# Output projection: the two column groups that fold the first attention half into their seven-product scheme move from the last two to the first two, with new step lengths, split times, residual fetches and weight-part placement

A Trainium2 kernel in Tile, reviewed for correctness before it was run.

## The reference

~~~python
import jax
import jax.numpy as jnp
from jax import lax
import numpy as np
D_MODEL = 2048
BATCH = 1
SEQ = 512
DEPTH = 1
CONV_WIDTH = D_MODEL // 2
CONV_KERNEL = 31
ATTN_WIDTH = D_MODEL - CONV_WIDTH
N_HEADS = 16
HEAD_DIM = ATTN_WIDTH // N_HEADS
MIX_WIDTH = CONV_WIDTH + ATTN_WIDTH
DILATED_PATTERNS = ((128, 1), (512, 4), (2048, 16))
SPLITS = (CONV_WIDTH, CONV_WIDTH, CONV_WIDTH, ATTN_WIDTH, ATTN_WIDTH, ATTN_WIDTH, ATTN_WIDTH)
IN_WIDTH = sum(SPLITS)
SPLIT_POINTS = tuple(int(i) for i in np.cumsum(SPLITS)[:-1])
RMS_EPS = 1e-6
LN_EPS = 1e-5
MASK_VALUE = -1e30
kernel_name = "hybrid_conformer_conv_dilated_attn"
def rms_norm(x, g):
    xf = x.astype(jnp.float32)
    y = xf * lax.rsqrt(jnp.mean(xf * xf, axis=-1, keepdims=True) + RMS_EPS)
    return (y * g.astype(jnp.float32)).astype(x.dtype)
def layer_norm(x, g, b):
    xf = x.astype(jnp.float32)
    mu = jnp.mean(xf, axis=-1, keepdims=True)
    var = jnp.mean(jnp.square(xf - mu), axis=-1, keepdims=True)
    y = (xf - mu) * lax.rsqrt(var + LN_EPS)
    return (y * g.astype(jnp.float32) + b.astype(jnp.float32)).astype(x.dtype)
def causal_depthwise_conv(u, w, b):
    k, c = w.shape
    y = lax.conv_general_dilated(
        u, w[:, None, :].astype(u.dtype), window_strides=(1,),
        padding=[(k - 1, 0)], dimension_numbers=("NWC", "WIO", "NWC"),
        feature_group_count=c)
    return y + b.astype(u.dtype)
def dilated_window_attention(q, k, v, window, dilation):
    b, s, h, dh = q.shape
    nb = window // dilation
    sub_len = -(-s // dilation)
    n_blk = -(-sub_len // nb)
    s_pad = n_blk * nb * dilation
    pad = ((0, 0), (0, s_pad - s), (0, 0), (0, 0))
    def to_blocks(t):
        return jnp.pad(t, pad).reshape(b, n_blk, nb, dilation, h, dh)
    def with_prev(t):
        prev = jnp.concatenate([jnp.zeros_like(t[:, :1]), t[:, :-1]], axis=1)
        return jnp.concatenate([prev, t], axis=2)
    qb = to_blocks(q)
    kb = with_prev(to_blocks(k))
    vb = with_prev(to_blocks(v))
    scores = jnp.einsum("bnqrhd,bnkrhd->bnrhqk", qb, kb,
                        preferred_element_type=jnp.float32) * (dh ** -0.5)
    qi = jnp.arange(nb)[:, None]
    ki = jnp.arange(2 * nb)[None, :]
    delta = nb + qi - ki
    band = (delta >= 0) & (delta <= nb)
    valid = band[None] & ((jnp.arange(n_blk)[:, None, None] > 0) | (ki[None] >= nb))
    scores = jnp.where(valid[None, :, None, None], scores, MASK_VALUE)
    m = jnp.max(scores, axis=-1, keepdims=True)
    p = jnp.exp(scores - m)
    l = jnp.sum(p, axis=-1)
    o = jnp.einsum("bnrhqk,bnkrhd->bnqrhd", p.astype(v.dtype), vb,
                   preferred_element_type=jnp.float32)
    o = o / jnp.transpose(l, (0, 1, 4, 2, 3))[..., None]
    lse = jnp.transpose(m[..., 0] + jnp.log(l), (0, 1, 4, 2, 3))
    o = o.reshape(b, s_pad, h, dh)[:, :s]
    lse = lse.reshape(b, s_pad, h)[:, :s]
    return o, lse
def dilated_attention_mixture(q, k, v):
    outs, lses = [], []
    for window, dilation in DILATED_PATTERNS:
        o, lse = dilated_window_attention(q, k, v, window, dilation)
        outs.append(o)
        lses.append(lse)
    w = jax.nn.softmax(jnp.stack(lses, axis=0), axis=0)
    return jnp.einsum("pbsh,pbshd->bshd", w, jnp.stack(outs, axis=0))
def hybrid_layer(x, norm_g, w_in, conv_w, conv_b, conv_norm_g, conv_norm_b,
                 conv_pw_w, conv_pw_b, q_norm_g, k_norm_g, w_out):
    bsz, s, _ = x.shape
    h = rms_norm(x, norm_g)
    z = h @ w_in
    a_val, a_glu, a_gate, q, k, v, b_gate = jnp.split(z, SPLIT_POINTS, axis=-1)
    u = a_val * jax.nn.sigmoid(a_glu)
    u = causal_depthwise_conv(u, conv_w, conv_b)
    u = jax.nn.silu(layer_norm(u, conv_norm_g, conv_norm_b))
    u = u @ conv_pw_w + conv_pw_b
    y_a = u * jax.nn.silu(a_gate)
    q = rms_norm(q.reshape(bsz, s, N_HEADS, HEAD_DIM), q_norm_g)
    k = rms_norm(k.reshape(bsz, s, N_HEADS, HEAD_DIM), k_norm_g)
    v = v.reshape(bsz, s, N_HEADS, HEAD_DIM)
    o = dilated_attention_mixture(q, k, v).astype(x.dtype)
    y_b = o.reshape(bsz, s, ATTN_WIDTH) * jax.nn.silu(b_gate)
    y = jnp.concatenate([y_a, y_b], axis=-1) @ w_out
    return x + y
def setup_inputs(seed: int = 0) -> dict:
    key = jax.random.key(seed)
    ks = jax.random.split(key, 13)
    f32 = jnp.float32
    nrm = lambda k, shape, scale: jax.random.normal(k, shape, f32) * scale
    return {
        "x": nrm(ks[0], (BATCH, SEQ, D_MODEL), 1.0),
        "norm_g": 1.0 + nrm(ks[1], (DEPTH, D_MODEL), 0.02),
        "w_in": nrm(ks[2], (DEPTH, D_MODEL, IN_WIDTH), D_MODEL ** -0.5),
        "conv_w": nrm(ks[3], (DEPTH, CONV_KERNEL, CONV_WIDTH), CONV_KERNEL ** -0.5),
        "conv_b": nrm(ks[4], (DEPTH, CONV_WIDTH), 0.01),
        "conv_norm_g": 1.0 + nrm(ks[5], (DEPTH, CONV_WIDTH), 0.02),
        "conv_norm_b": nrm(ks[6], (DEPTH, CONV_WIDTH), 0.01),
        "conv_pw_w": nrm(ks[7], (DEPTH, CONV_WIDTH, CONV_WIDTH), CONV_WIDTH ** -0.5),
        "conv_pw_b": nrm(ks[8], (DEPTH, CONV_WIDTH), 0.01),
        "q_norm_g": 1.0 + nrm(ks[9], (DEPTH, HEAD_DIM), 0.02),
        "k_norm_g": 1.0 + nrm(ks[10], (DEPTH, HEAD_DIM), 0.02),
        "w_out": nrm(ks[11], (DEPTH, MIX_WIDTH, D_MODEL), MIX_WIDTH ** -0.5),
    }
def reference(x, norm_g, w_in, conv_w, conv_b, conv_norm_g, conv_norm_b,
              conv_pw_w, conv_pw_b, q_norm_g, k_norm_g, w_out):
    for i in range(DEPTH):
        x = hybrid_layer(x, norm_g[i], w_in[i], conv_w[i], conv_b[i],
                         conv_norm_g[i], conv_norm_b[i], conv_pw_w[i], conv_pw_b[i],
                         q_norm_g[i], k_norm_g[i], w_out[i])
    return x
_drawn_inputs = setup_inputs
def setup_inputs(seed=0):
    import zlib
    import numpy as np
    out = dict(_drawn_inputs(seed))
    spreads = {}
    factors = {'norm_g': 6.809,
     'conv_b': 36.335,
     'conv_norm_g': 33.959,
     'conv_norm_b': 64.0,
     'conv_pw_b': 52.396,
     'q_norm_g': 8.0,
     'k_norm_g': 8.0}
    for name, (base, spread) in spreads.items():
        noise = np.random.default_rng([zlib.crc32(name.encode()), seed]).standard_normal(out[name].shape)
        drawn = base * np.exp(spread * noise) if base else spread * noise
        out[name] = jnp.asarray(drawn.astype(out[name].dtype))
    for name, factor in factors.items():
        out[name] = (out[name] * factor).astype(out[name].dtype)
    return out
~~~

## The kernel before

This version passed the check below.

Parts that the change does not touch are left out, as marked.

~~~python
import math
from contextlib import ExitStack
import numpy as np
import concourse.bass as bass
import concourse.tile as tile
from concourse import mybir
from concourse._compat import with_exitstack
F32 = mybir.dt.float32
R32 = mybir.dt.float32r
F16 = mybir.dt.float16
BF16 = mybir.dt.bfloat16
I32 = mybir.dt.int32
AF = mybir.ActivationFunctionType
OP = mybir.AluOpType
AX = mybir.AxisListType
P = 128
S = 512
D = 2048
C = 1024
KC = D // P
NT = S // P
TAPS = 31
DH = 64
RING = 8
PARTS = 4
FIRST = 2
SLOTS = 35
LP = 4
H = S // 2
WARM = 9
KU = 4
PERIOD = {0: 32, 1: 32}
PHASE = 2
START = 180
NORM_FROM = 37
PACE = 1230
RMS_EPS = 1e-6
LN_EPS = 1e-5
QK_SHIFT = 10
P_SHIFT = 14
V_SHIFT = 13
G_SHIFT = 8
TOP = 15
GROUPS = [("vg", 0), ("vg", 1), ("vg", 2), ("vg", 3), ("q", 0), ("k", 0), ("v", 0), ("bg", 0), ("q", 1), ("k", 1), ("v", 1),
          ("ag", 0), ("ag", 1), ("bg", 1), ("pw", 0), ("pw", 1)]
JOINED = (2, 3)
GROUPS += [("wb", g) for g in range(4) if g not in JOINED] + [("wa", g) for g in range(4)]
OUT_K = {"wb": (2,), "wa": (3, 0, 1)}
SEVEN = (("vg", 3), ("q", 0), ("v", 0))
LAST_SEVEN = SEVEN[-1]
SUM_FROM = 58
SUM_STEP = 10
PACE_2 = 1480
MEASURE = 12
# ... lines 55 to 71 left out
def layer(ctx: ExitStack, tc: tile.TileContext, xt, w1, w2, w3, g_in, conv_w, conv_b,
          ln_g, ln_b, pw_b, q_g, k_g, table, out):
    nc = tc.nc
    A, G, T = nc.scalar, nc.gpsimd, nc.tensor
    V = Weighed(nc.vector)
    pool = lambda name, bufs, **kw: ctx.enter_context(tc.tile_pool(name=name, bufs=bufs, **kw))
    PS = bass.MemoryType.PSUM
# ... lines 79 to 83 left out
    small = pool("small", 4)
    wide = pool("wide", 8)
    att = pool("att", 4)
    lin_ps = pool("lin_ps", LP, space=PS)
    s_ps = pool("s_ps", 8 - LP, space=PS)
    ctx.enter_context(tc.manual_schedule())
    def slot(name):
        return slots.tile([P, S], F32, name=name, tag="slot")
    def wide_tile(name, shape, dt):
        return wide.tile(shape, dt, name=name, tag="wide")
    def temp(name, dt=F32, shape=None):
        return tmp.tile(shape or [P, S], dt, name=name, tag="tmp")
    def col(name, **kw):
        return small.tile([P, 1], F32, name=name, **kw)
    calendar = {}
    clock = [-1]
    def after(n, fn):
        calendar.setdefault(clock[0] + max(n, 1), []).append(fn)
    ones = const.tile([P, P], F32, name="ones")
    V.memset(ones, 1.0)
    ones16 = const.tile([P, P], BF16, name="ones16")
    V.memset(ones16, 1.0)
    gcol = const.tile([P, KC], F32, name="gcol")
    nc.scalar.dma_start(gcol, g_in)
    A.activation(small.tile([P, 1], F32, name="warm", bufs=1), ones[:, 0:1], AF.Copy)
    cw = const.tile([P, 8, TAPS], F32, name="cw")
    cb = const.tile([P, 8], F32, name="cb")
    lng = const.tile([P, 8], F32, name="lng")
    lnb = const.tile([P, 8], F32, name="lnb")
    pwb = const.tile([P, 8], F32, name="pwb")
    qg = const.tile([P, DH], F32, name="qg")
    kg = const.tile([P, DH], F32, name="kg")
    tab = const.tile([P, S], F32, name="tab")
    wz = const.tile([P, P], F16, name="wz")
    G.memset(wz, 0.0)
    wps = s_ps.tile([P, S], F32, name="ps_s")
    for _ in range(WARM):
        T.matmul(wps, wz, wz[:, None, :].to_broadcast([P, NT, P]), start=True, stop=True)
    half = const.tile([P, 1], F32, name="half")
# ... lines 123 to 125 left out
    ident = const.tile([P, P], F16, name="ident")
# ... lines 127 to 132 left out
    gmax = const.tile([P, 1], F32, name="gmax")
    ginv = const.tile([P, 1], F32, name="ginv")
    gp = qg
    sc = const.tile([P, 1], F32, name="sc")
    nsc = const.tile([P, 1], F32, name="nsc")
# ... lines 138 to 152 left out
    junk = const.tile([P, KU * S], mybir.dt.uint8, name="junk")
# ... lines 154 to 156 left out
    def bound(name, sums, done, top=TOP):
        bufs = 8 if name == "w" else 1
        scale = small.tile([P, 1], F32, name=f"{name}s", bufs=bufs)
        inv = small.tile([P, 1], F32, name=f"{name}i", bufs=bufs)
        n = sums.shape[-1]
        def sum_up():
            ps = s_ps.tile([P, S], F32, name="ps_s")
# ... lines 164 to 173 left out
    gs = const.tile([P, KC], F32, name="gs")
    xinv = const.tile([P, 1], F32, name="xinv")
    def x_consts():
        gsq = small.tile([P, 1], BF16, name="gsq", bufs=1)
# ... lines 178 to 183 left out
    def u_consts():
        usq = small.tile([P, 2], BF16, name="usq", bufs=1)
# ... lines 186 to 202 left out
    def load(i, cuts=(0, KU)):
        if i < len(units):
            w, g, p = units[i][:3]
            raw[i] = raw_pool.tile([P, KU, S], F32, name="wf")
# ... lines 207 to 211 left out
    def measure(i):
        if n_exact <= i < len(units):
# ... lines 214 to 216 left out
            if group not in sums:
                sums[group] = small.tile([P, len(mine)], BF16, name="wsum")
# ... lines 219 to 224 left out
    def exact_hi(n):
        i, k = divmod(n, KU)
        wt = parts[i, k] = part_pool.tile([P, 2, S], R32, name="wr", tag="part")
# ... lines 228 to 236 left out
    def split_hi(i):
        if i < n_plain:
            parts[i] = [part_pool.tile([P, KU, S], F16, name=n, tag="part") for n in ("wh", "wl")]
# ... lines 240 to 248 left out
    def split16(src, scale, name):
        t = slots.tile([P, 2, S], F16, name=name, tag="slot")
# ... lines 251 to 258 left out
    def split_x(k):
# ... lines 260 to 263 left out
        elif k < 8:
            t = att.tile([P, 2, S], R32, name="xr", tag="att")
            h, l = t[:, 0, :], t[:, 1, :]
        else:
            h, l = (slots.tile([P, S], R32, name=n, tag="slot") for n in ("hh", "hl"))
# ... lines 269 to 279 left out
    def norm_x(k):
        t = xn[k] = slot("xn")
        V.scalar_tensor_tensor(t, xraw.pop(k), gs[:, k:k + 1], rrow, op0=OP.mult, op1=OP.mult)
        n = slots.tile([P, 2, S], F16, name="x16", tag="slot")
# ... lines 284 to 287 left out
    def sum_x(j):
# ... lines 289 to 292 left out
        if j % 2 == 0:
            tx_pair[:] = [p.tile([P, 2, 2, 2, H], F16, name="tx", tag=tag) for p, tag in ((wide, "wide"), (att, "att"))]
# ... lines 295 to 308 left out
    rstd = const.tile([P, NT], F32, name="rstd")
    rrow = slot("rrow")
    def token_rsqrt(acc, n, eps, c, row):
        pt = s_ps.tile([P, S], F32, name="ps_s")
# ... lines 313 to 324 left out
        ps = s_ps.tile([P, S], F32, name="ps_s")
# ... lines 326 to 336 left out
    def evac_scale(group):
        if group not in escale:
            other = {"pw": "u", "wa": "yab", "wb": "yb0"}.get(group[0])
            e = escale[group] = small.tile([P, 1], F32, name="esc")
            G.tensor_tensor(e, wscale[group][1], scales[other][1] if other else xinv, op=OP.mult)
        return escale[group]
    def evac_vg(g, m, ps):
# ... lines 344 to 362 left out
        else:
# ... lines 364 to 367 left out
            else:
                V.scalar_tensor_tensor(t, ps, evac_scale(("vg", g)), glu.pop(i), op0=OP.mult, op1=OP.mult)
    def evac_gate(store, group, m, ps):
        if group == ("ag", 0):
            if m % 2 == 0:
# ... lines 373 to 383 left out
    def norm_qk(store, z, sq, n, to):
        ss = small.tile([P, 8], F32, name="ss")
# ... lines 386 to 421 left out
    def begin_v(half_i):
        e = evac_scale(("v", half_i))
        osc = oscale[half_i] = small.tile([P, 1], F32, name="osc", bufs=2)
# ... lines 425 to 434 left out
    def conv():
# ... lines 436 to 462 left out
        mean = s_ps.tile([P, S], F32, name="ps_s")
# ... lines 464 to 487 left out
        c = small.tile([P, NT], F32, name="lncol")
# ... lines 489 to 504 left out
    WIDTH = [P * (i + 1) for i in range(NT)]
    FROM = [sum(WIDTH[:i]) for i in range(NT)]
    ALL = sum(WIDTH)
    def put_y(part, i, y):
        at = i + {"b0": 0, "a": 4, "b1": 12}[part]
        if not ysum:
            ysum.append(small.tile([P, 16], BF16, name="ysum", bufs=1))
        row_squares(y, ysum[0][:, at:at + 1], S)
        yf[part][i] = y
        if part == "b0" and len(yf[part]) == 4:
            after(2, lambda: bound("yb0", ysum[0][:, :4], lambda s, v: scales.update(yb0=(s, v)), TOP - 1))
        elif part != "b0":
            if part == "a" and i >= 4:
# ... lines 518 to 523 left out
    def y_sums(c, y, k, below):
        b11, b12 = (y[k][:, f:f + H] for f in (0, H))
        b21, b22 = (y[below][:, f:f + H] for f in (0, H))
        t12, t34 = slot("ysum"), slot("ysum")
        t1, t2, t3, t4 = t12[:, :H], t12[:, H:], t34[:, :H], t34[:, H:]
        V.tensor_sub(t1, b11, b12)
        V.tensor_sub(t3, b12, b22)
        def rest():
            V.tensor_add(t2, b22, t1)
            V.tensor_sub(t4, b21, t2)
        after(1, rest)
        for name, t in (("b11", b11), ("b21", b21), ("b22", b22), ("t1", t1), ("t2", t2), ("t3", t3), ("t4", t4)):
            if name[0] == "t" or not c:
                yt[name + c, k] = t
    place = {}
    def block(name, k, s):
        with_ = {"b11": "t4", "b21": "t1", "t3": "t2", "t4c": "t3c", "t2c": "t1c"}.get(name)
        if name == "b22":
            if k % 2 == 0:
                place["b22", k // 2] = slots.tile([P, 2, 2, H], F16, name="y16", tag="slot")
            t = place["b22", k // 2][:, k % 2]
        elif name[-1] == "d":
            if ("d", k) not in place:
                place["d", k] = att.tile([P, 4, 2, H], F16, name="y16", tag="att")
            t = place["d", k][:, int(name[1]) - 1]
        elif with_:
            place[with_, k] = slots.tile([P, 2, 2, H], F16, name="y16", tag="slot")
# ... lines 551 to 557 left out
    def plain(part, k, s):
        t = slots.tile([P, 2, S], F16, name="y16", tag="slot")
# ... lines 560 to 569 left out
    def b0_parts():
# ... lines 571 to 574 left out
        for k in range(2):
            after(6 + 3 * k, lambda k=k: y_sums("d", y, k, k + 2))
            for n in range(4):
                after(21 + 2 * (2 * n + k), lambda name=f"t{n + 1}d", k=k: block(name, k, s))
    def y_parts(s, v):
        scales["yab"] = (s, v)
        n = 0
        for name in ("b11", None, "t4", "b21", "t1", "t3", "t2", "b22", "t4c", "t3c", "t2c", "t1c"):
            for k in range(2 if name and name[-1] == "c" else 4):
                after(1 + n * 3 // 4, lambda name=name, k=k: block(name, k, s) if name else plain("b1", k, s))
                n += 1
    def gate_o(i):
        if i in ob and i in bg:
# ... lines 588 to 590 left out
    def two_heads(pair):
        hf, p4 = divmod(pair, 4)
        halves = (slice(0, DH), slice(DH, P))
        st = [small.tile([P, 4 * NT], F32, name=f"st{a}") for a in range(2)]
        top, neg, total, root = ([t[:, j * NT:(j + 1) * NT] for t in st] for j in range(4))
        x = [att.tile([P, ALL], F32, name="sx", tag="att") for _ in range(2)]
        got = {}
        def scores(tiles):
            ps = {}
            for group in tiles:
                for a in range(2):
                    bank = s_ps.tile([P, S], F32, name="ps_s")
                    for n, i in enumerate(group):
                        f = sum(WIDTH[j] for j in group[:n])
                        ps[i, a] = bank[:, f:f + WIDTH[i]]
            order = [i for group in tiles for i in group]
            for i in order:
                w = WIDTH[i]
                for n, (q, k) in enumerate(((0, 0), (0, 1), (1, 0))):
                    for a, rows in enumerate(halves):
                        T.matmul(ps[i, a], qk["q", hf][p4 // 2][rows, p4 % 2, q, i * P:w],
                                 qk["k", hf][p4 // 2][rows, p4 % 2, k, :w], start=n == 0, stop=n == 2)
            for i in order:
                w = WIDTH[i]
                for a in range(2):
                    V.tensor_tensor_reduce(x[a][:, FROM[i]:FROM[i] + w], ps[i, a], tab[:, S - w:], scale=1.0, scalar=-3e38,
                                           op0=OP.add, op1=OP.max, accum_out=top[a][:, i:i + 1])
        def shift(a):
            V.tensor_scalar(neg[a], top[a], nsc, None, op0=OP.mult)
# ... lines 620 to 625 left out
        def high(a, i):
            if i == 0:
                got["p", a] = att.tile([P, 2 * ALL], F16, name="hl", tag="att")
            xi = x[a][:, FROM[i]:FROM[i] + WIDTH[i]]
            hi, r = got["p", a][:, FROM[i]:FROM[i] + WIDTH[i]], root[a][:, i:i + 1]
            A.activation(hi, xi, AF.Copy, scale=r)
        def low(a, i):
            hi, lo = (got["p", a][:, f + FROM[i]:f + FROM[i] + WIDTH[i]] for f in (0, ALL))
            V.scalar_tensor_tensor(lo, x[a][:, FROM[i]:FROM[i] + WIDTH[i]], root[a][:, i:i + 1], hi,
                                   op0=OP.mult, op1=OP.subtract)
        def turn(a):
            got["t", a] = att.tile([P, 2 * ALL // P, P], F16, name="pt", tag="att")
            nc.sync.dma_start(got["t", a], got["p", a], transpose=True)
        def values():
            got["o"] = po = s_ps.tile([P, S], F32, name="ps_o", tag="ps_s")
            for i in range(NT):
                for j in range(i + 1):
                    for n, (vp, pp) in enumerate(((0, 0), (1, 0), (0, 1))):
                        for a, rows in enumerate(halves):
                            T.matmul(po[rows, i * P:(i + 1) * P],
                                     vs[hf][j // 2][:, j % 2, 2 * p4 + a, vp * DH:(vp + 1) * DH],
                                     got["t", a][:, pp * (ALL // P) + FROM[i] // P + j, :],
                                     start=j == n == 0, stop=j == i and n == 2)
        def put():
            if pair in bg:
                ob[pair] = got["o"]
            else:
                ob[pair] = slot("opair")
                A.activation(ob[pair], got["o"], AF.Copy)
            gate_o(pair)
        plan = [(0, lambda: scores(((3,),))), (3, lambda: scores(((0, 2), (1,))))]
# ... lines 657 to 667 left out
    def attention(hf):
        start = max(clock[0] + 28, max(at_pair.values(), default=0) + PERIOD[0])
        start += (PHASE - start) % 8
        for p4 in range(4):
            at_pair[4 * hf + p4] = start + p4 * PERIOD[hf]
            def begin(pair=4 * hf + p4):
                end_pair(pair - 1)
                plan, values, put = two_heads(pair)
# ... lines 676 to 681 left out
                after(PERIOD[hf], lambda: end_pair(pair))
            after(at_pair[4 * hf + p4] - clock[0], begin)
    def evac(group, m, ps):
        kind, g = group
# ... lines 686 to 697 left out
        elif kind == "pw":
            t = temp("ya")
            V.tensor_scalar(t, ps, evac_scale(group), pwb[:, i:i + 1], op0=OP.mult, op1=OP.add)
            y = ag.pop(i)
            def gate():
                V.tensor_mul(y, y, t)
                put_y("a", i, y)
            after(1, gate)
        elif kind == "wb":
            r = res[i // 2][:, i % 2]
            V.scalar_tensor_tensor(r, ps, evac_scale(group), r, op0=OP.mult, op1=OP.add)
    res = {}
    rows_of = lambda t, j: t[2 * j * P:2 * (j + 1) * P].rearrange("(m p) t -> p m t", p=P)
    def fetch_res(j):
        res[j] = wide_tile("res", [P, 2, S], F32)
        nc.sync.dma_start(res[j], rows_of(xt, j))
# ... lines 714 to 724 left out
    def exact_matmuls(n):
# ... lines 726 to 733 left out
        for m, a, b in terms[6 * second:][:6]:
            if k == 0 and a == b == 0:
                banks[group, m] = lin_ps.tile([P, S], F32, name="ps_l")
# ... lines 737 to 740 left out
    def slot_matmuls(i, m, half_i):
        kind, g = group = units[i][3:]
        first_u, last_u = i == of_group[group][0], i == of_group[group][-1]
        if first_u and half_i == 0:
            banks[group, m] = lin_ps.tile([P, S], F32, name="ps_l")
# ... lines 746 to 753 left out
            if kind in ("q", "k", "v"):
                tri(ps, (act[0][:, ms], act[1][:, ms]), (wh[:, wk, :], wl[:, wk, :]), first, last)
            else:
                tri(ps, (wh[:, wk, ms], wl[:, wk, ms]), act, first, last)
        if last_u and half_i == 1:
            return lambda: evac(group, m, banks.pop((group, m)))
    LENGTH = [22] + [28 if g in JOINED else 21 for g in range(1, 4)]
    BEGIN = [8 * n_plain + sum(LENGTH[:g]) for g in range(5)]
    SUMS = {"s3": ("a11", "a21"), "s2": ("a21", "a22"), "s4": ("a22", "a12")}
    PLACE = {"s1": "a11", "s3": "a21", "s2": "a22", "s4": "a12"}
    wparts, plain_w, last, negative, joined_scale = {}, [], [], {}, {}
    split = [set() for _ in range(4)]
    def seven_parts(g):
        if g == 4:
            return []
        of = of_group["wa", g]
        def block(name):
            b = PLACE.get(name[:2] if name[0] == "s" else "", name[:3])
            if name[-1] in "cd":
# ... lines 773 to 775 left out
            return t[:, :, H * (b[1] == "2"):][:, :, :H]
        def add(name):
            c = name[2:]
            if name[:2] == "s1":
                V.tensor_tensor(block("a11" + c), block("a22" + c), block("a11" + c), op=OP.subtract)
            elif c == "c" and g == 2:
                x, to = SUMS[name[:2]]
                V.tensor_tensor(block(to + c), block(to + c), block(x + c), op=OP.add)
            else:
                x, to = SUMS[name[:2]]
                nc.gpsimd.dma_start(block(to + c), block(x + c), accum_op=OP.add)
        done = split[g]
        def hi(name):
            if name[-1] == "c":
                t = slots.tile([P, 2, 2, H], F16, name="wsc", tag="slot")
            elif name[-1] == "d":
                t = att.tile([P, 2, 2, H], F16, name="wsd", tag="att")
            else:
                t = part_pool.tile([P, 2, KU, H], F16, name="ws", tag="part")
            wparts[g, name] = t
            A.activation(t[:, 0], block(name), AF.Copy, scale=scale_of(name))
        def scale_of(name):
            return joined_scale[g] if name[-1] == "d" else wscale["wa", g][0]
        def lo(name):
            t = wparts[g, name]
            V.scalar_tensor_tensor(t[:, 1], block(name), scale_of(name), t[:, 0], op0=OP.mult, op1=OP.subtract)
            done.add(name)
            if done >= {"s1d", "s2d", "s3d", "s4d"} and g in JOINED and of[3] in raw:
                free(of[3])
            if done >= {"s1", "s3"} and of[1] in raw:
                free(of[1])
            if done >= {"s2", "s4"} and of[2] in raw:
                free(of[2])
            if done >= {"s1c", "s2c", "s3c", "s4c"} and of[0] in raw:
# ... lines 810 to 815 left out
        def plain_hi():
            if not plain_w:
                plain_w.extend(att.tile([P, KU, S], F16, name=n, tag="att") for n in ("wh", "wl"))
            A.activation(plain_w[0], raw[of[0]], AF.Copy, scale=wscale["wa", g][0])
        def plain_lo():
            V.scalar_tensor_tensor(plain_w[1], raw[of[0]], wscale["wa", g][0], plain_w[0], op0=OP.mult, op1=OP.subtract)
            free(of[0])
        if g == 0:
            adds = [(3, "s1", add), (4, "s4", add), (-2, "s2", add), (-8, "s3", add)]
            begin = {"a11": -6, "a22": -4, "a12": 0, "s1": 5, "s3": 8, "s2": 12, "s4": 16}
        elif g in JOINED:
            adds = [(n + d, name + c, add) for name, n in (("s1", 8), ("s4", 2), ("s2", -2), ("s3", -16))
                    for d, c in enumerate(("", "c", "d"))]
            begin = {"a11": -8, "a22": -4, "a12": -1, "s3": 4, "s2": 8, "s1": 11, "s4": 15}
        else:
            adds = [(5, "s1", add), (6, "s1c", add), (-1, "s4", add), (0, "s4c", add), (-3, "s2", add), (-2, "s2c", add),
                    (-16, "s3", add), (-15, "s3c", add)]
            begin = {"a11": -6, "a22": -4, "a12": -2, "s3": 0, "s2": 4, "s1": 7, "s4": 10}
        plan = []
        for name, n in begin.items():
            for d, c in enumerate(("", "c", "d")[:1 + (g > 0) + (g in JOINED)]):
                plan += [(n + d, name + c, hi), (n + d + 1, name + c, lo)]
        plan = [(n, lambda name=name, fn=fn: fn(name)) for n, name, fn in plan + adds]
        return plan if g else [(-8, plain_hi), (-6, plain_lo)] + plan
    def both_scales(g):
        if g not in negative:
            e = evac_scale(("wa", g))
            ne = small.tile([P, 1], F32, name="nesc")
            G.tensor_scalar(ne, e, -1.0, None, op0=OP.mult)
            negative[g] = e, ne
            if g in JOINED:
                t = joined_scale[g] = small.tile([P, 1], F32, name="wjs", bufs=2)
# ... lines 848 to 850 left out
    def seven_products(g):
        e, ne = both_scales(g)
        bank = lambda pool, name: pool.tile([P, 2, H], F32, name=name, tag=name)
        ps, got = {}, {}
        r = {f"{a + 1}{b + 1}": res[2 * g + a][:, :, b * H:(b + 1) * H] for a in range(2) for b in range(2)}
        k3 = units[of_group["wa", g][0]][2] * KU
        LAST_3 = ((0, 0, H), (1, 0, P), (1, P, H))
        banks_of = {"p1": (("a11", "b11"),), "u": (("a22", "t4"),), "x": (("a12", "b21"),), "p7": (("s3", "t3"),),
                    "p6": (("s2", "t2"),), "p5": (("s1", "t1"),), "z": (("s4", "b22"),)}
        if g == 0:
            banks_of.update(v=("22",), z=("12", ("s4", "b22")), u=("21", ("a22", "t4")), x=("11", ("a12", "b21")))
        else:
            banks_of = {name: tuple((w + c, b + c) for c in ("", "c", "d")[:2 + (g in JOINED)])
                        for name, ((w, b),) in banks_of.items()}
        def spot(name, m):
            if name not in ps:
                pool, tag = (s_ps, "ps_s") if name in ("x", "z") + ("p6",) * (g > 0) else (lin_ps, "ps_l")
                ps[name] = [pool.tile([P, 2, H], F32, name=tag, tag=tag) for _ in range(3 if (g, name) == (3, "z") else 1)]
            if len(ps[name]) == 1:
                return ((ps[name][0][:, m], slice(0, H)),)
            return tuple((t[:, 0, :to - f], slice(f, to)) for t, (mt, f, to) in zip(ps[name], LAST_3) if mt == m)
        def product(name, n, m):
            what = banks_of[name][n]
            rows = 2 if what[0][-1] in "cd" else KU
            for to, tokens in spot(name, m):
                first, last_ = (m == 0, m == 1) if len(ps[name]) == 1 else (True, True)
                for k in range(rows):
# ... lines 878 to 884 left out
                    tri(to, ws, [t[:, tokens] for t in ys], first and n == k == 0,
                        last_ and n == len(banks_of[name]) - 1 and k == rows - 1)
        def into(block, name, scale=e):
            V.scalar_tensor_tensor(r[block], ps[name][0], scale, r[block], op0=OP.mult, op1=OP.add)
        def add(block, t, op=OP.add):
            V.tensor_tensor(r[block], r[block], t, op=op)
        def store(block, m=slice(0, 2), f=0, to=H, queue=nc.sync):
            a, b = (int(c) - 1 for c in block)
            queue.dma_start(rows_of(out, 2 * g + a)[:, m, b * H + f:b * H + to], r[block][:, m, f:to])
        def alone():
            s = got["s"] = temp("p1", shape=[P, 2, H])
            A.activation(s, ps["p1"][0], AF.Copy, scale=e)
        def less(t, name, minus):
            V.scalar_tensor_tensor(t, ps[name][0], e, minus, op0=OP.mult, op1=OP.subtract)
        def both():
            q = got["s"]
            less(q, "p6", q)
            h = temp("p67", shape=[P, 2, H])
            V.scalar_tensor_tensor(h, ps["p7"][0], e, q, op0=OP.mult, op1=OP.add)
            add("12", q, OP.subtract)
            for block in ("22", "21"):
                add(block, h)
                if g == 0 or block == "21":
                    store(block)
        def end(m, f, to, queue=nc.sync):
            for t, tokens in spot("z", m):
                if tokens.start == f and tokens.stop == to:
                    o = r["12"][:, m, tokens]
                    V.scalar_tensor_tensor(o, t, e, o, op0=OP.mult, op1=OP.add)
            store("12", slice(m, m + 1), f, to, queue)
        def final():
            into("12", "z")
            store("12")
        if g == 0:
            plan = [(2, alone), (4, lambda: into("22", "v")), (6, lambda: add("11", got["s"])), (12, lambda: into("21", "u")),
                    (14, lambda: (into("11", "x"), store("11"))), (16, lambda: into("22", "p5", ne)),
                    (17, lambda: into("12", "p5")), (20, both)]
            order = (("p1", 0), ("v", 0), ("z", 0), ("u", 0), ("x", 0), ("u", 1), ("x", 1), ("p5", 0), ("p7", 0), ("p6", 0), ("z", 1))
            plan += [(2 * n + m, lambda name=name, k=k, m=m: product(name, k, m)) for n, (name, k) in enumerate(order)
                     for m in range(2)]
        else:
            w = LENGTH[g] // 7
            plan = [(w, alone), (2 * w, lambda: into("21", "u")), (2 * w + 1, lambda: add("11", got["s"])),
                    (3 * w, lambda: (into("11", "x"), store("11"))), (5 * w, both),
                    (6 * w, lambda: (into("22", "p5", ne), store("22"))), (6 * w, lambda: into("12", "p5"))]
            for n, name in enumerate(("p1", "u", "x", "p7", "p6", "p5", "z")):
                if (g, name) != (3, "z"):
                    plan += [(w * n + at, lambda name=name, k=k, m=m: product(name, k, m))
                             for at, k, m in ((0, 0, 0), (1, 0, 1), (2, 1, 0), (2, 1, 1), (3, 2, 0), (3, 2, 1))[:2 * w - 2]]
        if g < 3:
            calendar.setdefault(BEGIN[g + 1], []).append(final)
            return plan
        plan += [(6 * w + n, lambda k=k, m=m: product("z", k, m))
                 for n, k, m in ((0, 0, 0), (1, 1, 0), (1, 2, 0), (2, 0, 1), (3, 1, 1), (3, 2, 1))]
        plan += [(6 * w + 3, lambda: end(0, 0, H))]
        last.extend([lambda: end(1, 0, P), lambda: end(1, P, H, nc.scalar)])
        return plan
    IN_SUMS = {"s1": ("a22", "a21"), "s2": ("a21", "a11"), "s4": ("a11", "a12")}
    IN_PLACE = {"s1": "a21", "s2": "a11", "s3": "a21", "s4": "a12"}
    ORDER = (("A", "a11", "b11"), ("C", "a12", "b21"), ("B", "s1", "t1"), ("A", "s2", "t2"), ("D", "a22", "t4"),
             ("A", "s3", "t3"), ("B", "s4", "b22"))
    def input_products(i0):
        kind, g = group = units[i0][3:]
        by_token = kind in ("q", "k", "v")
        weights, bank, got, done, free = {}, {}, {}, set(), set()
        e = {}
        def block(name, pair):
            b = IN_PLACE.get(name, name)
            return raw[i0 + 2 * pair + (b[2] == "2")][:, :, H * (b[1] == "2"):][:, :, :H]
        def add(name, pair):
            if name == "s3":
                V.tensor_tensor(block("a21", pair), block("a11", pair), block("a22", pair), op=OP.subtract)
            else:
                x, to = IN_SUMS[name]
                nc.gpsimd.dma_start(block(to, pair), block(x, pair), accum_op=OP.add)
        def hi(name, pair):
            t = weights[name, pair] = part_pool.tile([P, 2, KU, H], F16, name="ws", tag="part")
            A.activation(t[:, 0], block(name, pair), AF.Copy, scale=wscale[group][0])
        def lo(name, pair):
            t = weights[name, pair]
            V.scalar_tensor_tensor(t[:, 1], block(name, pair), wscale[group][0], t[:, 0], op0=OP.mult, op1=OP.subtract)
            done.add((name, pair))
            for j in range(4):
                mine = ("s4", "a22") if j % 2 else ("s2", "s3")
                if all((n, j // 2) in done for n in mine) and all(m in free for m in range(j)) and j not in free:
                    free.add(j)
                    raw.pop(i0 + j)
                    load(i0 + j + RING)
# ... lines 973 to 980 left out
        def product(n, pair, m):
            to, w, x = ORDER[n]
            if to not in bank:
                bank[to] = lin_ps.tile([P, 2, H], F32, name="ps_l", tag="ps_l")
            ps, ms = bank[to][:, m], slice(m * P, (m + 1) * P)
            opens = n == [o[0] for o in ORDER].index(to)
            for k in range(KU):
                t, xs = weights[w, pair], x_part(x, pair, k)
                first, last_ = opens and pair == m == k == 0, pair == m == 1 and k == KU - 1
                if by_token:
                    tri(ps, [x[:, ms] for x in xs], (t[:, 0, k], t[:, 1, k]), first, last_, not opens)
                else:
                    tri(ps, [t[:, j, k, ms] for j in range(2)], xs, first, last_, not opens)
        def scales_of():
            if kind == "v":
                e.update(p=2.0 ** -V_SHIFT, n=-2.0 ** -V_SHIFT)
                return
            p = evac_scale(group)
            n = small.tile([P, 1], F32, name="nesc")
            G.tensor_scalar(n, p, -1.0, None, op0=OP.mult)
            e.update(p=p, n=n)
        flat = lambda name: bank[name].rearrange("p m t -> p (m t)")
        def copy(to, name, by="p"):
            got[to] = slot("cb")
            A.activation(got[to], flat(name), AF.Copy, scale=e[by])
        def joint(to, name, other, by="p"):
            got[to] = got.pop(other)
            V.scalar_tensor_tensor(got[to], flat(name), e[by], got[to], op0=OP.mult, op1=OP.add)
            bank.pop(name)
        def fourth():
            p5 = got.pop("p5")
            got["22"] = got.pop("nw")
            V.tensor_tensor(got["22"], got["22"], p5, op=OP.subtract)
        count = [0]
        def out(name):
# ... lines 1016 to 1038 left out
            else:
                sq = temp("sq")
                A.activation(sq, t, AF.Square)
                if kind == "k":
                    V.tensor_mul(by_head(t), by_head(t), gp[:, None, :].to_broadcast([P, 8, DH]))
                def to(store, src):
                    for m in range(2):
                        turn_qk(store[x], 2 * z + m, src[:, 2 * m:2 * m + 2])
# ... lines 1047 to 1067 left out
    for i in range(4):
        raw[i] = raw_pool.tile([P, KU, S], F32, name="wf")
# ... lines 1070 to 1086 left out
    def startup(n):
        s, second = divmod(n, 2)
        todo = []
        if not second:
            if s + 3 < KU * n_exact:
                todo += [lambda: exact_hi(s + 3), lambda: exact_lo(s + 3)]
            if s + 2 < KC:
                todo.append(lambda: split_x(s + 2))
        if n == 0:
            for k in range(1, KC):
# ... lines 1097 to 1110 left out
    def due_now():
        return [fn for n in sorted(n for n in calendar if n <= clock[0]) for fn in calendar.pop(n)]
    calendar.setdefault(8 * of_group["pw", 0][0] + 6, []).append(b0_parts)
    for i in range(n_plain):
        kind, g = group = units[i][3:]
        if group in SEVEN:
            if i == of_group[group][0]:
# ... lines 1118 to 1137 left out
                later = [(n - 28, fn) for n, fn in plan if n >= 28]
                if units[n_next][3:] not in SEVEN:
                    for n, fn in later:
                        after(8 * n_next + n - clock[0], fn)
# ... lines 1142 to 1146 left out
        if exact:
            order = [(None, None)] * 8
        else:
            order = [(m, hf) for m in range(4) for hf in range(2)]
            extra = [[] for _ in range(8)]
            if i == n_plain - 1:
                for n, fn in seven_parts(0):
                    if n < 0:
                        extra[n].append(fn)
            if i + 1 < len(units) and units[i + 1][3:] in SEVEN:
                ahead[i + 1] = input_products(i + 1)
                for n, fn in ahead[i + 1]:
                    if n < 0:
                        extra[n].append(fn)
            else:
                extra[0].append(lambda: split_hi(i + 1))
                extra[2].append(lambda: split_lo(i + 1))
            if i + 1 < len(units) and units[i + 1][3] == "wb":
                for m in range(2):
                    extra[4 * m].append(lambda m=m: fetch_res(2 * units[i + 1][4] + m))
        if kind == "pw":
            need = KU * units[i][2] + KU - 1
            while need not in u16:
                next(convolution)
        for n, (m, hf) in enumerate(order):
            clock[0] = 8 * i + n
            if exact:
                extra = {n: startup(clock[0])}
            due = due_now()
            for fn in extra[n] + due if exact else due + extra[n]:
                fn()
            run_conv()
# ... lines 1179 to 1181 left out
        if kind == "k" and i == of_group[group][-1]:
            attention(g)
    for g in range(4):
        plan = seven_parts(g) + [(n + LENGTH[g], fn) for n, fn in seven_parts(g + 1)] + seven_products(g)
        for n in range(LENGTH[g]):
            clock[0] = BEGIN[g] + n
            if n == (15, 7, 12, -1)[g]:
                both_scales(g + 1)
            if n == 0 and g + 2 in JOINED:
                for m in range(2):
                    fetch_res(2 * (g + 2) + m)
            for fn in calendar.pop(clock[0], []):
                fn()
            for k, fn in plan:
                if k == n:
                    fn()
    for fn in last:
        fn()
    assert not calendar
_INS = ["xt", "w1", "w2", "w3", "g_in", "conv_w", "conv_b", "ln_g", "ln_b", "pw_b", "q_g", "k_g", "table"]
def kernel(x, norm_g, w_in, conv_w, conv_b, conv_norm_g, conv_norm_b, conv_pw_w, conv_pw_b,
# ... lines 1203 to 1210 left out
    lo, hi = slice(0, S), slice(S, C)
    order = []
    for g in range(4):
        a, b = slice(256 * g, 256 * g + P), slice(256 * g + P, 256 * g + 256)
        order.append(np.concatenate([glu[:, a], val[:, a], glu[:, b], val[:, b]], axis=1))
    of = {"q": q, "k": k, "v": v, "ag": a_gate, "bg": b_gate}
    order += [of[kind][:, (lo, hi)[g]] for kind, g in IN_W1 if kind != "vg"]
    tiled = lambda ws: c(np.stack([w.reshape(-1, P, S).transpose(1, 0, 2) for w in ws]))
    halves = lambda w, n: [w[:, i * S:(i + 1) * S] for i in range(n)]
    arrays = {
        "xt": c(np.asarray(x)[0].T),
        "w1": tiled(order),
        "w2": tiled(halves(np.asarray(conv_pw_w)[0], 2)),
        "w3": tiled(halves(np.asarray(w_out)[0], 4)),
# ... lines 1225 to 1235 left out
    args = [nc.dram_tensor(f"{n}_dram", arrays[n].shape, F32, kind="ExternalInput").ap() for n in _INS]
    args.append(nc.dram_tensor("out_dram", (D, S), F32, kind="ExternalOutput").ap())
# ... lines 1238 to 1242 left out
~~~

## The change

The output projection computes four column groups with a seven-product block scheme. Two of them (`JOINED`) also fold in the first attention half, and the other two get it from a separate plain `wb` pass. The change joins groups 0 and 1 instead of 2 and 3, so the last two groups are short and the joined operands are released earlier. Group 0 gets an 18-entry product order over 29 steps, with its own times for the extra `d` weight parts. Two of those parts borrow `wide` slots while `att` is full, and the residual fetches and scale computations move to match.

~~~diff
--- before.py
+++ after.py
@@ -42,9 +42,9 @@
 G_SHIFT = 8
 TOP = 15
 GROUPS = [("vg", 0), ("vg", 1), ("vg", 2), ("vg", 3), ("q", 0), ("k", 0), ("v", 0), ("bg", 0), ("q", 1), ("k", 1), ("v", 1),
           ("ag", 0), ("ag", 1), ("bg", 1), ("pw", 0), ("pw", 1)]
-JOINED = (2, 3)
+JOINED = (0, 1)
 GROUPS += [("wb", g) for g in range(4) if g not in JOINED] + [("wa", g) for g in range(4)]
 OUT_K = {"wb": (2,), "wa": (3, 0, 1)}
 SEVEN = (("vg", 3), ("q", 0), ("v", 0))
 LAST_SEVEN = SEVEN[-1]
@@ -577,8 +577,9 @@
             for n in range(4):
                 after(21 + 2 * (2 * n + k), lambda name=f"t{n + 1}d", k=k: block(name, k, s))
     def y_parts(s, v):
         scales["yab"] = (s, v)
+        both_scales(0)
         n = 0
         for name in ("b11", None, "t4", "b21", "t1", "t3", "t2", "b22", "t4c", "t3c", "t2c", "t1c"):
             for k in range(2 if name and name[-1] == "c" else 4):
                 after(1 + n * 3 // 4, lambda name=name, k=k: block(name, k, s) if name else plain("b1", k, s))
@@ -756,9 +757,9 @@
             else:
                 tri(ps, (wh[:, wk, ms], wl[:, wk, ms]), act, first, last)
         if last_u and half_i == 1:
             return lambda: evac(group, m, banks.pop((group, m)))
-    LENGTH = [22] + [28 if g in JOINED else 21 for g in range(1, 4)]
+    LENGTH = [29, 28, 21, 21]
     BEGIN = [8 * n_plain + sum(LENGTH[:g]) for g in range(5)]
     SUMS = {"s3": ("a11", "a21"), "s2": ("a21", "a22"), "s4": ("a22", "a12")}
     PLACE = {"s1": "a11", "s3": "a21", "s2": "a22", "s4": "a12"}
     wparts, plain_w, last, negative, joined_scale = {}, [], [], {}, {}
@@ -788,9 +789,10 @@
         def hi(name):
             if name[-1] == "c":
                 t = slots.tile([P, 2, 2, H], F16, name="wsc", tag="slot")
             elif name[-1] == "d":
-                t = att.tile([P, 2, 2, H], F16, name="wsd", tag="att")
+                near = (g, name) in ((0, "a11d"), (0, "a22d"))
+                t = (wide if near else att).tile([P, 2, 2, H], F16, name="wsd", tag="wide" if near else "att")
             else:
                 t = part_pool.tile([P, 2, KU, H], F16, name="ws", tag="part")
             wparts[g, name] = t
             A.activation(t[:, 0], block(name), AF.Copy, scale=scale_of(name))
@@ -820,21 +822,23 @@
         def plain_lo():
             V.scalar_tensor_tensor(plain_w[1], raw[of[0]], wscale["wa", g][0], plain_w[0], op0=OP.mult, op1=OP.subtract)
             free(of[0])
         if g == 0:
-            adds = [(3, "s1", add), (4, "s4", add), (-2, "s2", add), (-8, "s3", add)]
-            begin = {"a11": -6, "a22": -4, "a12": 0, "s1": 5, "s3": 8, "s2": 12, "s4": 16}
+            adds = [(-8, "s3", add), (-2, "s2", add), (3, "s1", add), (4, "s4", add),
+                    (-7, "s3d", add), (5, "s2d", add), (10, "s1d", add), (13, "s4d", add)]
+            begin = {"a11": -6, "a11d": -4, "a22": -3, "a22d": 4, "a12": 0, "s1": 6, "a12d": 11, "s3": 12, "s1d": 14, "s2": 15,
+                     "s3d": 18, "s4": 20, "s2d": 21, "s4d": 24}
         elif g in JOINED:
             adds = [(n + d, name + c, add) for name, n in (("s1", 8), ("s4", 2), ("s2", -2), ("s3", -16))
-                    for d, c in enumerate(("", "c", "d"))]
+                    for c, d in (("", 0), ("c", 1), ("d", 6 * (name != "s3")))]
             begin = {"a11": -8, "a22": -4, "a12": -1, "s3": 4, "s2": 8, "s1": 11, "s4": 15}
         else:
             adds = [(5, "s1", add), (6, "s1c", add), (-1, "s4", add), (0, "s4c", add), (-3, "s2", add), (-2, "s2c", add),
                     (-16, "s3", add), (-15, "s3c", add)]
             begin = {"a11": -6, "a22": -4, "a12": -2, "s3": 0, "s2": 4, "s1": 7, "s4": 10}
         plan = []
         for name, n in begin.items():
-            for d, c in enumerate(("", "c", "d")[:1 + (g > 0) + (g in JOINED)]):
+            for c, d in (("", 0), ("c", 1), ("d", 6))[:1 + (g > 0) * (1 + (g in JOINED))]:
                 plan += [(n + d, name + c, hi), (n + d + 1, name + c, lo)]
         plan = [(n, lambda name=name, fn=fn: fn(name)) for n, name, fn in plan + adds]
         return plan if g else [(-8, plain_hi), (-6, plain_lo)] + plan
     def both_scales(g):
@@ -857,9 +861,10 @@
         LAST_3 = ((0, 0, H), (1, 0, P), (1, P, H))
         banks_of = {"p1": (("a11", "b11"),), "u": (("a22", "t4"),), "x": (("a12", "b21"),), "p7": (("s3", "t3"),),
                     "p6": (("s2", "t2"),), "p5": (("s1", "t1"),), "z": (("s4", "b22"),)}
         if g == 0:
-            banks_of.update(v=("22",), z=("12", ("s4", "b22")), u=("21", ("a22", "t4")), x=("11", ("a12", "b21")))
+            banks_of = {name: ((w, b), (w + "d", b + "d")) for name, ((w, b),) in banks_of.items()}
+            banks_of.update(v=("22",), **{name: (block,) + banks_of[name] for name, block in (("z", "12"), ("u", "21"), ("x", "11"))})
         else:
             banks_of = {name: tuple((w + c, b + c) for c in ("", "c", "d")[:2 + (g in JOINED)])
                         for name, ((w, b),) in banks_of.items()}
         def spot(name, m):
@@ -915,14 +920,17 @@
         def final():
             into("12", "z")
             store("12")
         if g == 0:
-            plan = [(2, alone), (4, lambda: into("22", "v")), (6, lambda: add("11", got["s"])), (12, lambda: into("21", "u")),
-                    (14, lambda: (into("11", "x"), store("11"))), (16, lambda: into("22", "p5", ne)),
-                    (17, lambda: into("12", "p5")), (20, both)]
-            order = (("p1", 0), ("v", 0), ("z", 0), ("u", 0), ("x", 0), ("u", 1), ("x", 1), ("p5", 0), ("p7", 0), ("p6", 0), ("z", 1))
-            plan += [(2 * n + m, lambda name=name, k=k, m=m: product(name, k, m)) for n, (name, k) in enumerate(order)
-                     for m in range(2)]
+            plan = [(3, alone), (5, lambda: into("22", "v")), (7, lambda: add("11", got["s"])), (14, lambda: into("21", "u")),
+                    (17, lambda: (into("11", "x"), store("11"))), (20, lambda: into("22", "p5", ne)),
+                    (21, lambda: into("12", "p5")), (26, both)]
+            n = 0
+            for name, k in (("p1", 0), ("p1", 1), ("v", 0), ("z", 0), ("u", 0), ("x", 0), ("u", 1), ("u", 2), ("x", 1), ("x", 2),
+                            ("p5", 0), ("p5", 1), ("p7", 0), ("p7", 1), ("p6", 0), ("p6", 1), ("z", 1), ("z", 2)):
+                joined = banks_of[name][k][0][-1] == "d"
+                plan += [(n + m * (not joined), lambda name=name, k=k, m=m: product(name, k, m)) for m in range(2)]
+                n += 1 if joined else 2
         else:
             w = LENGTH[g] // 7
             plan = [(w, alone), (2 * w, lambda: into("21", "u")), (2 * w + 1, lambda: add("11", got["s"])),
                     (3 * w, lambda: (into("11", "x"), store("11"))), (5 * w, both),
@@ -933,11 +941,10 @@
                              for at, k, m in ((0, 0, 0), (1, 0, 1), (2, 1, 0), (2, 1, 1), (3, 2, 0), (3, 2, 1))[:2 * w - 2]]
         if g < 3:
             calendar.setdefault(BEGIN[g + 1], []).append(final)
             return plan
-        plan += [(6 * w + n, lambda k=k, m=m: product("z", k, m))
-                 for n, k, m in ((0, 0, 0), (1, 1, 0), (1, 2, 0), (2, 0, 1), (3, 1, 1), (3, 2, 1))]
-        plan += [(6 * w + 3, lambda: end(0, 0, H))]
+        plan += [(n, lambda k=k, m=m: product("z", k, m)) for n, k, m in ((18, 0, 0), (19, 1, 0), (19, 0, 1), (20, 1, 1))]
+        plan += [(20, lambda: end(0, 0, H))]
         last.extend([lambda: end(1, 0, P), lambda: end(1, P, H, nc.scalar)])
         return plan
     IN_SUMS = {"s1": ("a22", "a21"), "s2": ("a21", "a11"), "s4": ("a11", "a12")}
     IN_PLACE = {"s1": "a21", "s2": "a11", "s3": "a21", "s4": "a12"}
@@ -1163,8 +1170,11 @@
                 extra[2].append(lambda: split_lo(i + 1))
             if i + 1 < len(units) and units[i + 1][3] == "wb":
                 for m in range(2):
                     extra[4 * m].append(lambda m=m: fetch_res(2 * units[i + 1][4] + m))
+            if (kind, g) == ("wb", 3):
+                for m in range(2):
+                    extra[4 * m].append(lambda m=m: fetch_res(m))
         if kind == "pw":
             need = KU * units[i][2] + KU - 1
             while need not in u16:
                 next(convolution)
@@ -1184,13 +1194,12 @@
     for g in range(4):
         plan = seven_parts(g) + [(n + LENGTH[g], fn) for n, fn in seven_parts(g + 1)] + seven_products(g)
         for n in range(LENGTH[g]):
             clock[0] = BEGIN[g] + n
-            if n == (15, 7, 12, -1)[g]:
+            if g == 0 and n in (16, 18):
+                fetch_res(n // 2 - 6)
+            if n == 15 and g < 3:
                 both_scales(g + 1)
-            if n == 0 and g + 2 in JOINED:
-                for m in range(2):
-                    fetch_res(2 * (g + 2) + m)
             for fn in calendar.pop(clock[0], []):
                 fn()
             for k, fn in plan:
                 if k == n:
~~~

## The check

The check is the build for the chip, then a run in the instruction-level simulator with its race detector on. The run must end, and the outputs must be finite and agree with the reference within bounds. The ways it can end:

A. it passes
B. a data race: two accesses to the same memory (SBUF, PSUM or DRAM) that nothing orders, a PSUM bank conflict among them
C. a semaphore race: a wait that different increments can meet, or an increment or clear that is not ordered with a wait and can change what the wait sees
D. deadlock or hang: instructions wait on each other for ever, whether the build finds the cycle, the simulator stops, or the run times out
E. NaN or inf turns up in an output or on the way
F. wrong values: finite, but they differ from the reference by more than the check allows
G. a read of memory that was never written or still holds another tile's data, or an access out of bounds
H. the build refuses the kernel: no space, an operand or instruction that the hardware rules do not allow, or a check of the builder such as low-precision accumulation
I. the chip stops the program with an error

## The review, before the run

Under `manual_schedule` a tile can be placed only if a slot's earlier tile has had its last access earlier in code order. The slot counts below follow that rule. Assuming two units per `pw` group, `n_plain` is 62. `BEGIN` is then 496, 525, 553, 574, 595, and the total matches the old one.

**`wide` (8 slots), least trusted.**
- `res` 4 to 7 come in before and during `wb` 2. `res[0]` comes at clock 488; `a11d` and then `res[1]` come at 492. That makes seven.
- `a11d` is last read at step 2. `a22d` lives over steps 4 to 13. `fetch_res(n // 2 - 6)` gives 2 and 3 at steps 16 and 18, for a total of eight.
- Older tenants are the risk. The `("ag", 0)` gates appear to be paired tiles, perhaps in `wide`, and would live until their `b11` blocks are split, one to four clocks after `y_parts`.
- If both such tiles were still live at 492, `res[1]` would be a ninth tile. That needs `y_parts` at about 491 or later. The last attention pair closes at 482, and a few clocks for the bound put `y_parts` near 486 to 490.

**`joined_scale[0]`.** `a11d` needs it at 492, and `both_scales(0)` now runs in `y_parts`. The old schedule read the plain b1 blocks at 498, and these are written up to seven clocks after `y_parts`. So `y_parts` runs by 492, and `due` runs before `extra`.

**`att` (4 slots).**
- Two hold the `d` activations, and `plain_w` holds two until step 10.
- Then a12d runs 11–16, s1d 14–19, s3d 18–22, s2d 21–25, s4d 24–28 and group 1's a11d from 27. There are never more than two at once.
- Group 1: [-2,3], [2,7], [5,11], [10,15], [14,19], [17,23], [21,27]. Again two at most.

**`part` (4 slots).**
- Group 0: a11 -6..1, a22 -3..12, a12 0..15, s1 6..18, s3 12..21, s2 15..24, s4 20..27, next a11 from 21. Among these the peak is four, at steps 12, 15 and 21.
- Groups 2 and 3 keep the old short pattern.

**In-place sums.**
- In one step, splits precede adds because the list is `plan + adds`. So a22 `lo` at -2 precedes s2 at -2, and a22d `lo` at 5 precedes s2d at 5.
- s1d at 10 follows s2d. s4d at 13 follows a12d `lo` at 12.
- In group 1, s2d at 4 follows `lo` at 3, and s4d at 8 follows `lo` at 6.
- The Trainium skill (DMA: Bandwidth & Descriptors) warns that accumulating DMAs need ordering against other accesses to the same bytes. Tile tracks these tiles and supplies it.

**Products and PSUM.**
- The 18 entries end at step 28, so 29 fits.
- Reads follow the last products: p1 2/3, v 4/5, u 13/14, x 16/17, p5 19/20, p6 25/26, z 28/29.
- Each bank that holds both m halves is opened only by m=0, n=0, k=0. By the Trainium skill (PSUM — Partial Sum Buffer) that clears the bank's written-bits, so the m=1 half then overwrites correctly.
- `lin_ps` and `s_ps` stay within four banks each. Group 3's three z tiles fit once x and p6 are gone.
- Group 3's new z list covers both entries and both m before `end` reads them.

**Weights.**
- Group 0 now spans units 62 to 65. Unit 65 should load near clock 450, ahead of its first scale use at 488.
- For wa2 the last unit loads at 517 and its scale is used at 540. For wa3 the figures are 542 and 568. Both margins exceed the old 20 and 21 clocks.
- `of[3]` is freed only after all four `d` sums are split.

**Residuals, small tiles, numerics.**
- Every `res` entry exists before its `seven_products` call.
- `wjs` has two buffers for two joined groups, and `esc` stays under four live.
- The arithmetic is the existing joined scheme with the same scale ratio. The `d` terms share banks and signs with the main terms.

The residual doubt is the unseen tenants of `wide` around clock 492.

A 80%, B 2%, C 1%, D 8%, E 1%, F 3%, G 2%, H 3%, I 0%.

Forecast: A.

## The result

The version passed the check. It also gave the right result on a Trainium2 chip.

## An earlier try

An earlier version of this change deadlocked:

~~~text
DeadlockException: Deadlock detected!
Tile wsd_6817 (needed by I-6818, InstActivation from kernel.py::797) is waiting for a slot of tag 'att' of pool 'att' (bufs=4); all of that tag's slots are held by wh_6755, wl_6756, y16_6512, y16_6540.
Tile wf_7104 (needed by I-7105, InstDMACopy from kernel.py::211) is waiting for a slot of tag 'wf' (without tag= or offset=, a tile's tag is its name) of pool 'raw' (bufs=8); all of that tag's slots are held by wf_5943, wf_6039, wf_6199, wf_6314, wf_6420, wf_6504, wf_6678, wf_6789.
If the tiles on a line above must be live at the same time, raise bufs= for their tag or give some of them another tag.
  line 1244, in kernel: with tile.TileContext(nc) as tc:
~~~

From that version to this one:

~~~diff
--- before.py
+++ after.py
@@ -784,19 +784,20 @@
                 V.tensor_tensor(block(to + c), block(to + c), block(x + c), op=OP.add)
             else:
                 x, to = SUMS[name[:2]]
                 nc.gpsimd.dma_start(block(to + c), block(x + c), accum_op=OP.add)
         done = split[g]
         def hi(name):
             if name[-1] == "c":
                 t = slots.tile([P, 2, 2, H], F16, name="wsc", tag="slot")
             elif name[-1] == "d":
-                t = att.tile([P, 2, 2, H], F16, name="wsd", tag="att")
+                near = (g, name) in ((0, "a11d"), (0, "a22d"))
+                t = (wide if near else att).tile([P, 2, 2, H], F16, name="wsd", tag="wide" if near else "att")
             else:
                 t = part_pool.tile([P, 2, KU, H], F16, name="ws", tag="part")
             wparts[g, name] = t
             A.activation(t[:, 0], block(name), AF.Copy, scale=scale_of(name))
         def scale_of(name):
             return joined_scale[g] if name[-1] == "d" else wscale["wa", g][0]
         def lo(name):
             t = wparts[g, name]
             V.scalar_tensor_tensor(t[:, 1], block(name), scale_of(name), t[:, 0], op0=OP.mult, op1=OP.subtract)
@@ -817,32 +818,32 @@
         def plain_hi():
             if not plain_w:
                 plain_w.extend(att.tile([P, KU, S], F16, name=n, tag="att") for n in ("wh", "wl"))
             A.activation(plain_w[0], raw[of[0]], AF.Copy, scale=wscale["wa", g][0])
         def plain_lo():
             V.scalar_tensor_tensor(plain_w[1], raw[of[0]], wscale["wa", g][0], plain_w[0], op0=OP.mult, op1=OP.subtract)
             free(of[0])
         if g == 0:
             adds = [(-8, "s3", add), (-2, "s2", add), (3, "s1", add), (4, "s4", add),
-                    (-7, "s3d", add), (4, "s2d", add), (10, "s1d", add), (13, "s4d", add)]
-            begin = {"a11": -6, "a11d": -4, "a22": -3, "a22d": 2, "a12": 0, "s1": 6, "a12d": 11, "s3": 12, "s1d": 14, "s2": 15,
-                     "s3d": 16, "s2d": 18, "s4": 20, "s4d": 22}
+                    (-7, "s3d", add), (5, "s2d", add), (10, "s1d", add), (13, "s4d", add)]
+            begin = {"a11": -6, "a11d": -4, "a22": -3, "a22d": 4, "a12": 0, "s1": 6, "a12d": 11, "s3": 12, "s1d": 14, "s2": 15,
+                     "s3d": 18, "s4": 20, "s2d": 21, "s4d": 24}
         elif g in JOINED:
             adds = [(n + d, name + c, add) for name, n in (("s1", 8), ("s4", 2), ("s2", -2), ("s3", -16))
-                    for d, c in enumerate(("", "c", "d"))]
+                    for c, d in (("", 0), ("c", 1), ("d", 6 * (name != "s3")))]
             begin = {"a11": -8, "a22": -4, "a12": -1, "s3": 4, "s2": 8, "s1": 11, "s4": 15}
         else:
             adds = [(5, "s1", add), (6, "s1c", add), (-1, "s4", add), (0, "s4c", add), (-3, "s2", add), (-2, "s2c", add),
                     (-16, "s3", add), (-15, "s3c", add)]
             begin = {"a11": -6, "a22": -4, "a12": -2, "s3": 0, "s2": 4, "s1": 7, "s4": 10}
         plan = []
         for name, n in begin.items():
-            for d, c in enumerate(("", "c", "d")[:1 + (g > 0) * (1 + (g in JOINED))]):
+            for c, d in (("", 0), ("c", 1), ("d", 6))[:1 + (g > 0) * (1 + (g in JOINED))]:
                 plan += [(n + d, name + c, hi), (n + d + 1, name + c, lo)]
         plan = [(n, lambda name=name, fn=fn: fn(name)) for n, name, fn in plan + adds]
         return plan if g else [(-8, plain_hi), (-6, plain_lo)] + plan
     def both_scales(g):
         if g not in negative:
             e = evac_scale(("wa", g))
             ne = small.tile([P, 1], F32, name="nesc")
             G.tensor_scalar(ne, e, -1.0, None, op0=OP.mult)
             negative[g] = e, ne
@@ -1164,21 +1165,21 @@
                 for n, fn in ahead[i + 1]:
                     if n < 0:
                         extra[n].append(fn)
             else:
                 extra[0].append(lambda: split_hi(i + 1))
                 extra[2].append(lambda: split_lo(i + 1))
             if i + 1 < len(units) and units[i + 1][3] == "wb":
                 for m in range(2):
                     extra[4 * m].append(lambda m=m: fetch_res(2 * units[i + 1][4] + m))
-            if kind == "wb":
+            if (kind, g) == ("wb", 3):
                 for m in range(2):
-                    extra[4 * m].append(lambda m=m: fetch_res(2 * (g - 2) + m))
+                    extra[4 * m].append(lambda m=m: fetch_res(m))
         if kind == "pw":
             need = KU * units[i][2] + KU - 1
             while need not in u16:
                 next(convolution)
         for n, (m, hf) in enumerate(order):
             clock[0] = 8 * i + n
             if exact:
                 extra = {n: startup(clock[0])}
             due = due_now()
@@ -1188,18 +1189,20 @@
             done = exact_matmuls(clock[0]) if exact else slot_matmuls(i, m, hf)
             if done:
                 done()
         if kind == "k" and i == of_group[group][-1]:
             attention(g)
     for g in range(4):
         plan = seven_parts(g) + [(n + LENGTH[g], fn) for n, fn in seven_parts(g + 1)] + seven_products(g)
         for n in range(LENGTH[g]):
             clock[0] = BEGIN[g] + n
+            if g == 0 and n in (16, 18):
+                fetch_res(n // 2 - 6)
             if n == 15 and g < 3:
                 both_scales(g + 1)
             for fn in calendar.pop(clock[0], []):
                 fn()
             for k, fn in plan:
                 if k == n:
                     fn()
     for fn in last:
         fn()
~~~

## Which parts matter

Each of these was run through the same check:

- the change without its part at lines 46 to 46 (from `JOINED = (2, 3)`) of the kernel before: was refused by the build ("IndexError: list index out of range /   line 1187, in layer: fn() /   line 842, in <lambda>: plan = [(n, lambda name=name, fn=fn: fn(name)) for n, name, fn in plan + adds]")

## Why

**`att`, four slots, no spare.** The earlier try decides this place. Its report says `wsd_6817` waits while the slots are held by `wh_6755, wl_6756, y16_6512, y16_6540`.
- The two `y16` tiles are the `place["d", k]` activations, which groups 0 and 1 both read.
- `wh` and `wl` are `plain_w`, first written at steps -8 and -6. They are last read by the plain `("x", 0)` product at steps 9 and 10.
- All four slots were held from `plain_lo` at step -6 on, so no `d` part could have been placed before one of them was released. The waiter is therefore the first `d` part, `a11d`, at step -4.

In code order the holders come first, then the waiter. Then comes the `("p1", 1)` product at step 2, which reads `a11d`, and only after it the plain products at steps 3 to 10 that release `wh` and `wl`. Kept in that order on TensorE, the release stands behind the product that needs the waiter. That is a cycle.

The cure is `near = (g, name) in ((0, "a11d"), (0, "a22d"))`, which puts the two `d` parts first written before step 10 in `wide`. The next one, `a12d`, starts at step 11, one step after `plain_w` ends.

**`wide`, eight slots.** The earlier try fetched `res` 0 to 3 during the two `wb` groups. With `res` 4 to 7 that filled all eight, so moving `a11d` there alone would have needed a ninth (not run). Now only `res` 0 and 1 of those four come early, and `if g == 0 and n in (16, 18):` brings 2 and 3. The count is six residuals plus `a11d` (to step 2) or `a22d` (steps 4 to 13), which is seven, and then eight.

**Later `d` parts.** The shown version uses `s3d` 18, `s2d` 21 and `s4d` 24, which keeps two beside the activations. With the earlier times 16, 18 and 22, steps 18 and 19 would hold `s1d`, `s3d` and `s2d`, five tiles in all. For group 1, the offset 6 in place of 2 does the same. Whether those overlaps would have closed a cycle or only stalled was not run.

**In-place sums.** `s2` adds into `a22`. `a22d` is split at steps 4 and 5, and its sum is at 5. `for n, name, fn in plan + adds` puts the split first. Had the sum stayed at 4, the high half would come from the old block and the low half from the summed one, giving wrong values (not run).

**`joined_scale[0]`.** `a11d` reads it at clock 492, but `seven_products(0)` is first called at 496. `both_scales(0)` in `y_parts` fills it in time. Without that line the lookup should fail while the kernel is built (not run).

**`JOINED` and group 0's tables belong together.** With `JOINED = (2, 3)` kept, the build stops with `IndexError: list index out of range`. Group 0's plan now names `d` parts unconditionally, while a group outside `JOINED` has only the three units of `OUT_K["wa"]`. The failing expression is in lines left out; `of[3]` fits.

**Not settled.** The report's `raw` line is probably downstream of the blocked splits. The clock at which `y_parts` runs, and the older tenants of `wide`, are not visible. The pass shows that `joined_scale[0]` is filled in time and that no deadlock over `wide` arises.

## On a chip

This version also gave the right result on a Trainium2 chip, so for that run little is left open. What remains is repetition: most of the blocks are summed in place by accumulating DMAs, and the Trainium skill (DMA: Bandwidth & Descriptors) says that nothing holds those bytes between the read and the write, so that another access has to wait for the DMA's semaphore. That the builder's waits cover every such pair rests on the simulator's race detector and the one result reported.

## The review in hindsight

The forecast was right. The deciding step was the lifetime count for `att`: "`plain_w` holds two until step 10", then `a12d` from 11 and "never more than two at once". The earlier try's report confirms that the two `d` activations and the two `plain_w` tiles fill the pool. The `wide` count of seven and then eight, and the order of splits before sums, also hold.

Two flaws are real but small. The opening rule, that a tile can be placed only if an earlier tenant's last access precedes it in code order, is a cautious way to count. It is stated as a necessity, and nothing printed shows that; a later release may only stall. The review also put its least trust in `wide`, yet `att` runs with no spare slot from step -6 to 10. `a11d` left there closes a cycle, and the review did not name that as the edge the design rests on.

## What to carry to other kernels

When work moves earlier in a schedule, list each tag's tiles with first write and last read in steps, and compare the largest overlap with `bufs`. Where a pool is exactly full, find the read that releases each holder. If, for every holder, an engine must pass the waiter's reader before it reaches that read, the build deadlocks, as the earlier try did. If a tile moves to another pool, recount that pool too. When a table is written for one member of a configurable set, check that the set still contains that member; here the mismatch stopped the build with an index error.
